# A change to a kernel

A Trainium2 kernel in raw Bass. Each change is traced through the code before it is run; then its result is given, and at the end why.

## The inputs

From the reference program:

~~~python
D_MODEL = 1024
BATCH = 1
SEQ = 512
DEPTH = 1
DEC_BATCH = 8
DEC_SEQ = 8
PAST_LEN = 4096
PAGE_SIZE = 128
RET_HEADS = 4
RET_DK = 128
RET_DV = 128
GLA_HEADS = 4
GLA_DK = 64
GLA_DV = 128
GLA_GATE_RANK = 16
GLA_GATE_NORM = 16.0
CHUNK = 64
ROPE_BASE = 10000.0
N_EXPERTS = 64
TOP_K = 8
N_GROUPS = 8
TOPK_GROUPS = 4
EXPERT_FF = 256
SHARED_FF = 256
ROUTED_SCALE = 2.5
MOE_BLOCK = 128
EPS = 1e-6
RET_QK_W = RET_HEADS * RET_DK
RET_V_W = RET_HEADS * RET_DV
GLA_QK_W = GLA_HEADS * GLA_DK
GLA_V_W = GLA_HEADS * GLA_DV
MIX_W = RET_V_W + GLA_V_W
IN_WIDTHS = (RET_QK_W, RET_QK_W, RET_V_W, RET_V_W,
             GLA_QK_W, GLA_QK_W, GLA_V_W, GLA_V_W, GLA_GATE_RANK)
IN_W = sum(IN_WIDTHS)
IN_SPLITS = tuple(int(s) for s in np.cumsum(IN_WIDTHS)[:-1])
kernel_name = "hybrid_retention_gla_moe_step"
_drawn_inputs = setup_inputs
def setup_inputs(seed: int = 0) -> dict:
    key = jax.random.key(seed)
    ks = jax.random.split(key, 32)
    f32 = jnp.float32
    def nrm(k, shape, scale):
        return jax.random.normal(k, shape, f32) * scale
    L = DEPTH
    D = D_MODEL
    return {
        "x_prompt": nrm(ks[0], (BATCH, SEQ, D), 1.0),
        "x_sample": nrm(ks[1], (DEC_BATCH, DEC_SEQ, D), 1.0),
        "state_ret": nrm(ks[2], (L, DEC_BATCH, RET_HEADS, RET_DK, RET_DV), 0.5),
        "state_gla": nrm(ks[3], (L, DEC_BATCH, GLA_HEADS, GLA_DK, GLA_DV), 1.0),
        "c_prompt": nrm(ks[4], (BATCH, D), 1.0),
        "c_sample": nrm(ks[5], (DEC_BATCH, D), 1.0),
        "w_ada": nrm(ks[6], (L, D, 6 * D), 0.2 * D ** -0.5),
        "b_ada": nrm(ks[7], (L, 6 * D), 0.02),
        "norm_pre_mix": 1.0 + nrm(ks[8], (L, D), 0.05),
        "norm_post_mix": 1.0 + nrm(ks[9], (L, D), 0.05),
        "norm_pre_ffn": 1.0 + nrm(ks[10], (L, D), 0.05),
        "norm_post_ffn": 1.0 + nrm(ks[11], (L, D), 0.05),
        "w_in": nrm(ks[12], (L, D, IN_W), D ** -0.5),
        "gla_gate_up": nrm(ks[13], (L, GLA_GATE_RANK, GLA_QK_W), GLA_GATE_RANK ** -0.5),
        "gla_gate_bias": nrm(ks[14], (L, GLA_QK_W), 0.1),
        "ret_norm_w": 1.0 + nrm(ks[15], (L, RET_HEADS, RET_DV), 0.05),
        "ret_norm_b": nrm(ks[16], (L, RET_HEADS, RET_DV), 0.02),
        "gla_norm_w": 1.0 + nrm(ks[17], (L, GLA_HEADS, GLA_DV), 0.05),
        "w_out": nrm(ks[18], (L, MIX_W, D), MIX_W ** -0.5),
        "w_router": nrm(ks[19], (L, D, N_EXPERTS), D ** -0.5),
        "router_bias": nrm(ks[20], (L, N_EXPERTS), 0.01),
        "w_exp_gate": nrm(ks[21], (L, N_EXPERTS, D, EXPERT_FF), D ** -0.5),
        "w_exp_up": nrm(ks[22], (L, N_EXPERTS, D, EXPERT_FF), D ** -0.5),
        "w_exp_down": nrm(ks[23], (L, N_EXPERTS, EXPERT_FF, D), EXPERT_FF ** -0.5),
        "w_sh_gate": nrm(ks[24], (L, D, SHARED_FF), D ** -0.5),
        "w_sh_up": nrm(ks[25], (L, D, SHARED_FF), D ** -0.5),
        "w_sh_down": nrm(ks[26], (L, SHARED_FF, D), SHARED_FF ** -0.5),
    }
def setup_inputs(seed=0):
    import zlib
    import numpy as np
    out = dict(_drawn_inputs(seed))
    spreads = {}
    factors = {'norm_post_mix': 6.328,
     'norm_pre_ffn': 2.808,
     'norm_post_ffn': 8.0,
     'ret_norm_w': 6.888,
     'ret_norm_b': 8.0,
     'gla_norm_w': 5.802}
    for name, (base, spread) in spreads.items():
        noise = np.random.default_rng([zlib.crc32(name.encode()), seed]).standard_normal(out[name].shape)
        drawn = base * np.exp(spread * noise) if base else spread * noise
        out[name] = jnp.asarray(drawn.astype(out[name].dtype))
    for name, factor in factors.items():
        out[name] = (out[name] * factor).astype(out[name].dtype)
    return out
~~~

## The kernel

This version passes the check below. Parts that the changes do not touch are left out, as marked.

~~~python
import concourse.bass as bass
from concourse import mybir
from concourse.alu_op_type import AluOpType as ALU
from contextlib import ExitStack
import numpy as np
F32 = mybir.dt.float32
F32R = mybir.dt.float32r
BF16 = mybir.dt.bfloat16
I32 = mybir.dt.int32
U32 = mybir.dt.uint32
ACT = mybir.ActivationFunctionType
AX = mybir.AxisListType
P = 128
D = 1024
KT = D // P
SEQ, SB, SS = 512, 8, 8
NS = SB * SS
N = SEQ + NS
PT = SEQ // P
NT = PT + 1
# ... lines 21 to 24 left out
NCH = SEQ // CH
# ... lines 26 to 32 left out
IN_W = C_GA + RANK
# ... lines 34 to 40 left out
CG = 32
# ... lines 42 to 45 left out
MAXC = -(-N // T)
MAX_BLOCKS = E + N * TOPK // T
MIN_BLOCKS = E
ECOL = E + 1
U = 4
# ... lines 51 to 57 left out
LAST_ORDER = (2, 0, 1, 4, 3)
HALF = D // 2
# ... lines 60 to 66 left out
for _n, _w in [("ident", P), ("selp", P), ("sum4", NS), ("ones", P), ("before", P), ("maskg", P), ("gmid", P), ("gcum", P), ("gend", P),
               ("gmid_s", NS), ("gcum_s", NS), ("gend_s", NS), ("maskg_s", NS), ("chunk", 2), ("chunk_s", SB),
               ("dret", H * SEQ), ("dret_s", H * NS), ("cos", NT * 64), ("sin", NT * 64), ("kpow", NT * H),
# ... lines 70 to 78 left out
ST0 = HT0 + KT * N
# ... lines 80 to 82 left out
W_COLS = (2 * KT * FF, FK * D)
def _constants():
# ... lines 85 to 107 left out
    j, t = np.arange(P)[:, None], np.arange(SEQ)[None, :]
# ... lines 109 to 115 left out
    pos = np.concatenate([np.arange(SEQ), np.tile(PAST + np.arange(SS), SB), np.zeros(P - NS)]).astype(np.float32)
# ... lines 117 to 121 left out
    for h, g in enumerate(GAMMA):
        for n in range(PT):
            kp[:, n, h] = np.float64(g) ** (SEQ - 1 - (n * P + i)) * scale
# ... lines 125 to 139 left out
def hybrid_step(nc, x_prompt, x_sample, state_ret, state_gla, c_prompt, c_sample, w_ada, b_ada, norm_pre_mix,
                norm_post_mix, norm_pre_ffn, norm_post_ffn, w_in, gla_gate_up, gla_gate_bias, ret_norm_w,
                ret_norm_b, gla_norm_w, w_out, w_router, router_bias, w_exp_gate, w_exp_up, w_exp_down, w_sh_gate,
                w_sh_up, w_sh_down, consts, w_ada_first, y_prompt, y_sample, ret_p, gla_p, ret_s, gla_s, mod_rows, h2_rows, expert_rows, kept_rows, gate_rows):
    ctx = ExitStack()
    with ctx:
        def sb(name, shape, dt=F32):
            return ctx.enter_context(nc.sbuf_tensor(name, shape, dt))
        def sem(name):
            return ctx.enter_context(nc.semaphore(name))
# ... lines 150 to 152 left out
        GW = 300
        NG = IN_W // GW
        hT_hi = over_arena("hT_hi", HT0, [P, KT, N])
        hT_lo = over_arena("hT_lo", MOD0, [P, KT, SEQ])
        hT_full = over_arena("hT_full", MOD0, [P, KT, SEQ], F32)
        hT_sample = over_arena("hT_sample", MOD0 + KT * SEQ, [P, KT, 2 * NS])
# ... lines 159 to 164 left out
        gu_hi = [over_arena(f"gu_hi{n}", at, [P, 2, SPLIT, FF]) for n, at in enumerate((WORK0 + W_COLS[0] + W_COLS[1], HT0))]
        gu_lo = [over_arena(f"gu_lo{n}", at, [P, 2, KT, FF]) for n, at in enumerate(GU_AT)]
        w_gu = [over_arena(f"w_gu{n}", at, [P, 2, KT, FF], F32) for n, at in enumerate(GU_AT)]
# ... lines 168 to 175 left out
        arena = ctx.enter_context(nc.sbuf_tensor("arena", [P, ARENA_W], F32))
# ... lines 177 to 191 left out
        hT = region(HT0, KT, N)
# ... lines 193 to 195 left out
        xT = region(PROJ0 + 3 * KT * 512, KT, N)
        mod1 = [region(PROJ0 + 3 * KT * 512 + KT * N + n * 512, 512) for n in range(2)]
        assert 3 * KT * 512 + KT * N + 2 * 512 <= NT * IN_W
# ... lines 199 to 201 left out
        w_mod2 = [region(at, 4, 512) for at in (MOD0 + 2 * D, MOD0 + 4 * D, HT0, HT0 + 4 * N)]
# ... lines 203 to 211 left out
        assert WORK0 + 3 * KT * GW == WORK0 + 7200 and 4800 + D <= 6 * D and KT * (SEQ + 2 * NS) == 5 * D
# ... lines 213 to 230 left out
        qkT = region(HT0, 2 * H, N)
# ... lines 232 to 248 left out
        gaT = region(WORK0 + 9344, N, rows=RANK)
# ... lines 250 to 254 left out
        x1 = region(PROJ0, NT, D)
        shared = region(PROJ0 + 5 * D, NT, D)
# ... lines 257 to 265 left out
        def small(*dims, rows=P):
            at = small_at[0]
            small_at[0] += int(np.prod(dims))
            assert small_at[0] <= _consts["dret"][0] + H * SEQ
# ... lines 270 to 290 left out
        sh_actT = [region(HB0 + 2 * D + t * FF, FK, P) for t in range(PT)] + [region(HB0 - 2 * T, FK, NS)]
        assert HB0 + 2 * D + PT * FF <= WORK0 and (NT + 2) * FF <= HB0 - XT0
        chunk_at = sb("chunk_at", [P, MAXC])
        chunks_used = sb("chunks_used", [E, MAXC])
        info = sb("info", [P, 2, NT * INFO], BF16)
        slot_info_kept = sb("slot_info_kept", [P, INFO * (MAX_BLOCKS + U)])
        token_idx = sb("token_idx", [P, U], I32)
        row_idx = sb("row_idx", [P, U], I32)
        slot_w = sb("slot_w", [P, U])
        COLS = [D] * PT + [HALF]
        ranks_low = [region(a, 4, COLS[t]) for t, a in enumerate((GU_AT[0], GU_AT[1], GU_AT[2], GU_AT[0], WORK0 + W_COLS[0]))]
        ranks_mid = [region(a, 2, COLS[t]) for t, a in enumerate((HT0, XT0, WORK0 + W_COLS[0] + W_COLS[1], ST0 + D, XT0 + 2 * D))]
        ranks_high = [region(a, 2, COLS[t]) for t, a in enumerate((ST0 + W_COLS[0], MOD0, MOD0 + 2 * D, _consts["dret"][0], HB0))]
        ffn_sum = [region(a, COLS[t]) for t, a in enumerate((HB0 + 2 * D, POS0, _consts["dret_s"][0], WORK0, ST0))]
        shared_again = [shared[:, t] for t in range(PT)] + [region(PROJ0 + 9 * D, HALF)]
        x1_again = [x1[:, t] for t in range(PT)] + [region(PROJ0 + 4 * D, HALF)]
        assert 2 * D + D <= HB0 - XT0
        assert HB0 + 3 * D <= WORK0 and POS0 + D <= XT0
        sq2 = region(WORK0 + 8 * D, D)
        bcg2 = [region(WORK0 + W_COLS[0] + W_COLS[1] + 2 * SPLIT * FF, D), region(HT0 + 2 * SPLIT * FF, HALF)]
# ... lines 311 to 318 stand in the diff
        s_ada = sem("w_ada_used")
        s_silu = sem("cond_silu")
        s_cT = sem("condT_psum")
        s_cTs = sem("condT_ready")
        s_mod = sem("mod_psum")
        s_mod_ev = sem("mod_rows_ready")
        s_fold = sem("mod_folded")
        s_mod_T = sem("mod_columns_psum")
        s_x = [sem("x_in0"), sem("x_in1")]
        s_ss = sem("square_sum")
        s_rs = sem("rstd_ready")
# ... lines 330 to 348 stand in the diff
        s_rot = sem("rotated")
        s_rtr = sem("qk_transposed")
        s_qkT = sem("qkT_ready")
        s_ks = sem("k_scaled")
        s_sc = sem("ret_scores")
        s_p = sem("ret_probs")
        s_ro = sem("ret_out_psum")
        s_roe = sem("ret_out_ready")
        s_rsc = sem("ret_s_scores")
        s_rp = sem("ret_s_probs_and_v_by_seq")
        s_rso = sem("ret_s_out")
        s_rsoe = sem("ret_s_out_ready")
        s_rkv = sem("ret_kv")
        s_rkve = sem("ret_kv_added")
        s_rst = sem("ret_state_psum")
        s_rste = sem("ret_state_ready")
        s_gat = sem("gaT_psum")
        s_gate = sem("gaT_ready")
        s_z = sem("gate_psum")
        s_ze = sem("gate_logits")
# ... lines 369 to 415 left out
        s_sy = sem("shared_psum_and_tail_sums")
# ... lines 417 to 438 left out
        s_ya = sem("y_rows_ready")
# ... lines 440 to 443 left out
        s_pulse = sem("gpsimd_pulse")
        s_sq = sem("head_squares_ready")
        s_rowtile = sem("row_tile_changed")
        s_yb = [sem(f"rank_rows_in{t}") for t in range(NT)]
        s_add = sem("combined")
        s_q3 = sem("ffn_square_sum")
        s_r3 = sem("ffn_rstd")
        s_fin = sem("out_ready")
        s_out = sem("outputs_stored")
        GS_BANK, GO_BANK = (5, 0), (7, 1)
        D_BANK, END_BANK = 7, 1
        SY_BANK = (0, 2)
        SGU_BANK = (5, 3)
        RT_BANK = (4, 4, 4, 2, 4)
        SHT_BANK = (6, 7, 6, 6, 5)
        GKV_BANK = (6, 6, 6, 6, 6, 5, 5, 5)
        def gla_sample_out(h):
            return ps[h // 2 * NS:(h // 2 + 1) * NS, GO_BANK[h % 2], h * DV:(h + 1) * DV]
        ON_PE = (2, 0, 1, 3)
        SUM_BANK = {2: 4, 0: 6, 1: 0, 3: 2}
# ... lines 464 to 469 stand in the diff
        def last_turn(eng):
            return eng.value_load(tab[0:1, 3, 0:1], min_val=-(-MIN_BLOCKS // U) - 1, max_val=-(-MAX_BLOCKS // U) - 1)
        @block.sync
        def _(sp):
            sp.dma_start(cond[0:1, :], c_prompt[:, :]).then_inc(s_cond, 16)
            sp.dma_start(cond[1:NCOND, :], c_sample[:, :]).then_inc(s_cond, 16)
            sp.dma_start(arena[:, 0:FIRST_W], consts[:, 0:FIRST_W]).then_inc(s_const, 16)
            def load_mod1(c):
                sp.dma_start(w_mod1[c % 3].rearrange("p k n -> p (k n)"), w_ada_first[c]).then_inc(s_wada[c], 16)
            def load_win(g):
                sp.dma_start(w_in_buf, win[:, :, bass.ds(g * GW, GW)]).then_inc(s_win, 16)
            for t in range(2):
                sp.dma_start(x_tile[t], tok_rows(x_prompt, x_sample, t)).then_inc(s_x[t], 16)
            sp.dma_start(x_pair, x_prompt[0, 2 * P:4 * P, :].rearrange("(t p) d -> p t d", p=P)).then_inc(s_fx, 16)
            sp.dma_start(x_tile[PT][0:NS], tok_rows(x_prompt, x_sample, PT)).then_inc(s_rows, 16)
            sp.dma_start(first_rows.rearrange("p a k -> p (a k)"), norm_pre_mix[:, :]).then_inc(s_rows, 16)
            load_mod1(0)
            win = w_in[0].rearrange("(k p) n -> p k n", p=P)
            load_win(0)
            load_mod1(1)
# ... lines 490 to 497 left out
            sp.dma_start(arena[:, FIRST_W:CONST_W], consts[:, FIRST_W:CONST_W]).then_inc(s_const, 16)
# ... lines 499 to 502 left out
            with sp.Fori(2, NG) as g:
                sp.wait_ge(s_wlo, g)
                load_win(g)
            sp.wait_ge(s_pj, NG * NT)
            sp.dma_start(s0_ret, state_ret[0].rearrange("b h d v -> d b h v")).then_inc(s_st, 16)
# ... lines 508 to 545 left out
            sp.dma_start(ret_p[0, 0].rearrange("h d v -> d h v"), ret_out).then_inc(s_st, 16)
            store_ret_state(H - 1)
            for n, w in enumerate((ret_norm_w, ret_norm_b, gla_norm_w)):
# ... lines 549 to 551 left out
            sp.wait_ge(s_st, 16 * 2)
# ... lines 553 to 573 left out
            for c in range(2):
                gates = mod_row[1, 1:NCOND, 2 + c].unsqueeze(1).broadcast_to([SB, SS, 512])
                sp.dma_start(gate_rows.rearrange("(b s) (c n) -> b s c n", s=SS, c=2)[:, :, c], gates).then_inc(s_bcg, 16)
# ... lines 577 to 586 left out
            for n, w in enumerate((w_sh_gate, w_sh_up)):
# ... lines 588 to 591 left out
            for b in range(SB):
                sp.dma_start(bc2_sample[b * SS:(b + 1) * SS].rearrange("p a (c n) -> p (a c) n", n=512),
                             mod_all[1 + b:2 + b, 0:6].broadcast_to([SS, 6, 512])).then_inc(s_bcg, 16)
# ... lines 595 to 605 left out
            def kept(first, buf):
                yield kept_rows[first:first + SEQ, :].rearrange("(t p) d -> p t d", p=P), buf[:, 0:PT]
                yield kept_rows[first + SEQ:first + N, :], buf[0:NS, PT]
# ... lines 609 to 624 left out
            for rows, buf in kept(0, x1):
                sp.dma_start(rows, buf).then_inc(s_mst, 16)
            sp.wait_ge(s_wo, NT + 1)
            for n, w in enumerate((w_exp_gate, w_exp_up)):
# ... lines 629 to 631 left out
            sp.wait_ge(s_out, 16 * 3 * H)
            load_gate_up(1, 1, False)
            load_down(1, 1, False)
            sp.wait_ge(s_mst, 32 + 32)
            load_gate_up(2, 2, False)
            sp.wait_ge(s_sye, NT)
            for rows, buf in kept(N, shared):
                sp.dma_start(rows, buf).then_inc(s_mst, 16)
            sp.wait_ge(s_mst, 32 + 64)
            load_gate_up(3, 3, False)
            sp.dma_start(bcg2[0].rearrange("p (c n) -> p c n", n=512), mod_row[1, 0:1, 2:4].broadcast_to([P, 2, 512])).then_inc(s_bcg, 16)
            sp.wait_ge(s_bcg, 16 * (SB + 2))
            sp.dma_start(bcg2[1], gate_rows.rearrange("t (c n) -> (t c) n", c=2)).then_inc(s_bcg, 16)
            last = last_turn(sp)
            with sp.Fori(0, last) as i:
                for b in range(U):
                    load_gate_up(i * U + (U + b), b, True)
                    load_down(i * U + (b + RING), (b + RING) % U, True)
            by_rank = expert_rows.rearrange("(k n) d -> n k d", n=N)
            by_rank_halves = expert_rows.rearrange("(k n) (c d) -> (n c) k d", n=N, c=2)
# ... lines 652 to 660 stand in the diff
            for t in range(3):
                sp.wait_ge(s_gu, last * U + (t + 1))
                rank_rows(ranks_low[t], 0, 4, t)
# ... lines 664 to 670 stand in the diff
            for t in LAST_ORDER:
                sp.wait_ge(s_yb[t], 16)
                if t == 3:
# ... lines 674 to 685 stand in the diff
                sp.dma_start(out, ranks_high[t][:, 1]).then_inc(s_out, 16)
            sp.wait_ge(s_out, 16 * (3 * H + NT))
        @block.gpsimd
        def _(g):
            steps = [0]
            def step(ins):
                steps[0] += 1
                ins.then_inc(s_g, 1)
                g.wait_ge(s_g, steps[0])
            g.sem_inc(s_free, 1)
            step(g.memset(minus_half[:, :], -0.5))
            def inverse_root(out, total, cols, width, ready):
                step(g.tensor_scalar(out, total, 1.0 / width, EPS, ALU.mult, ALU.add))
                g.tensor_tensor(out, out, minus_half[0:out.shape[0], 0:cols], ALU.pow).then_inc(ready, 1)
            for t in range(NT):
                R = ROWS[t]
                g.wait_ge(s_ss, t + 1)
                inverse_root(rstd[0:R, 0, t:t + 1], ss[0:R, 0, t:t + 1], 1, D, s_rs)
            for t in range(NT):
                R = ROWS[t]
# ... lines 706 to 715 left out
            last_gather = g.to_reg(N - 1)
            last_scatter = g.to_reg(N * TOPK - 1)
# ... lines 718 to 725 left out
            def scatter(j, b):
                g.wait_ge(s_ya, j + 2)
# ... lines 728 to 749 left out
            last = last_turn(g)
            turn(0, False, True)
            with g.Fori(1, last) as i:
                turn(i, False)
            turn(last, True)
            g.wait_ge(s_ys[U - 1], 16 * last + 16)
            g.sem_inc(s_tick, 1)
            for n, t in enumerate(LAST_ORDER):
# ... lines 758 to 760 left out
        def _(a):
            steps = [0]
            def step(ins):
                steps[0] += 1
                ins.then_inc(s_a, 1)
                a.wait_ge(s_a, steps[0])
            def high_part(g, b):
                a.wait_ge(s_win, 16 * g + 16)
# ... lines 769 to 772 left out
            a.sem_inc(s_ya, 1)
            a.wait_ge(s_cond, 32)
            a.activation(cond, cond, ACT.Silu).then_inc(s_silu, 1)
            def square(t):
# ... lines 777 to 779 left out
                elif t < PT:
                    a.wait_ge(s_fx, 16)
# ... lines 782 to 796 left out
            def hT_high_part(c):
# ... lines 798 to 801 left out
                for k in (2 * c, 2 * c + 1):
                    a.activation(hT_hi[:, k, 0:SEQ], xT[:, k, 0:SEQ], ACT.Identity, scale=scale1[:, k, 0:1], bias=shift1[:, k, 0:1]).then_inc(s_hT, 1)
# ... lines 804 to 824 left out
            with a.Fori(1, NG // 2) as i:
# ... lines 826 to 828 left out
            projected(NG - 1)
# ... lines 830 to 836 left out
            def decays(t):
# ... lines 838 to 846 left out
                nc_, to = (2, dec[:, :, 2 * t:2 * t + 2]) if t < PT else (SB, dec_s)
                a.activation(to, end[:, GK_W:GK_W + nc_ * HP].rearrange("p (h c) -> p h c", h=HP), ACT.Exp).then_inc(s_gxe, 1)
            a.wait_ge(s_ze, 3)
            parts = ((softplus[:, 0:PT], z_buf[:, 0:PT]), (softplus[0:NS, PT], z_buf[0:NS, PT]))
            for to, z in parts:
                step(a.activation(to, z, ACT.Abs))
            for to, z in parts:
                step(a.activation(to, to, ACT.Exp, scale=-1.0))
            for to, z in parts:
                a.activation(to, to, ACT.Ln, bias=1.0).then_inc(s_l, 1)
# ... lines 857 to 922 left out
            def x1_squares(t):
# ... lines 924 to 926 left out
                a.activation(sq_junk2[0:R], x1[0:R, t], ACT.Square, accum_out=ss[0:R, 2, t:t + 1]).then_inc(s_q2, 1)
# ... lines 928 to 951 left out
            def shared_out(t):
                R = ROWS[t]
                a.wait_ge(s_sy, t + 1)
                if t == PT:
                    a.wait_ge(s_sy, NT + 1)
                    for half in range(2):
                        o = a.activation(shared[0:R, t, half * 512:half * 512 + 512], ps[half * NS:(half + 1) * NS, SY_BANK[t % 2] + half], ACT.Copy)
                    o.then_inc(s_sye, 1)
                    return
                a.activation(shared[0:R, t].rearrange("p (c n) -> p c n", c=2), ps[0:R, SY_BANK[t % 2]:SY_BANK[t % 2] + 2],
# ... lines 962 to 1019 left out
            down_high(0, 0, 1)
            gate_up_high(2, 2, 0, 1)
            def turn(i, is_last):
                for b in range(U):
                    if not is_last or b + 1 < U:
                        silu(i * U + (b + 1), b + 1)
                    if not is_last or b + 2 < U:
                        x_high(i * U + (b + 2), b + 2)
                        gate_up_high(i * U + (b + 2), b + 2, 1, i + ((b + 2) // U + 1))
                    if not is_last or b + 1 < U:
                        down_high(i * U + (b + 1), b + 1, i + ((b + 1) // U + 1))
                        act_T_high(i * U + (b + 1), b + 1)
                    a.wait_ge(s_y, i * U + (b + 1))
                    a.wait_ge(s_wt, i * (2 * U) + (2 * b + 2))
                    a.wait_ge(s_free, i * U + (b + 1))
                    a.activation(y_rows[0:T, b % 2].rearrange("p (c n) -> p c n", c=2), ps[0:T, 2:4], ACT.Copy,
                                 scale=slot_w[0:T, b:b + 1]).then_inc(s_ya, 1)
                    if not is_last or b + 3 < U:
                        gate_up_high(i * U + (b + 3), b + 3, 0, i + ((b + 3) // U + 1))
            last = last_turn(a)
            with a.Fori(0, last) as i:
# ... lines 1041 to 1047 stand in the diff
                    a.wait_ge(s_sy, PAIRED)
                    o = a.activation(ss[:, 3, t:t + 1], ps[:, PAIR_BANK, 0:1], ACT.Copy)
                o.then_inc(s_q3, 1)
                a.wait_ge(s_q3, n + 1)
        @block.vector
        def _(v):
            steps = [0]
            def step(ins):
                steps[0] += 1
                ins.then_inc(s_v, 1)
                v.wait_ge(s_v, steps[0])
            def mark(ins, s, k):
                ins.then_inc(s, 1)
                v.wait_ge(s, k)
            def x_scaled(t):
                R = ROWS[t]
                v.wait_ge(s_rs, t + 1)
                v.tensor_scalar(x_tile[t][0:R], x_tile[t][0:R], rstd[0:R, 0, t:t + 1], None, ALU.mult).then_inc(s_h, 1)
            def xT_second_half(t):
                R = ROWS[t]
# ... lines 1068 to 1070 left out
            def mod1_fold(c):
# ... lines 1072 to 1078 left out
                mark(v.scalar_tensor_tensor(out=scale1[:, ks], in0=scale1[:, ks], scalar=1.0, in1=wide(2), op0=ALU.add, op1=ALU.mult), s_fold, c + 1)
            def hT_low_part(c):
# ... lines 1081 to 1084 left out
                for k in (2 * c, 2 * c + 1):
                    o = v.tensor_scalar(hT_full[:, k], xT[:, k, 0:SEQ], scale1[:, k, 0:1], shift1[:, k, 0:1], ALU.mult, ALU.add)
                step(o)
                v.wait_ge(s_hT, NT + 2 * c + 2)
                v.tensor_tensor(hT_lo[:, ks], hT_full[:, ks], hT_hi[:, ks, 0:SEQ].bitcast(F32), ALU.subtract).then_inc(s_hTl, 1)
                h = xT[:, ks, SEQ:N]
# ... lines 1091 to 1099 left out
            def sample_projected(g):
                v.wait_ge(s_pj, g * NT + NT)
                to = proj[0:NS, PT, bass.ds(g * GW, GW)]
                v.tensor_copy(to, ps[0:NS, PT, 0:GW]).then_inc(s_pjh, 1)
                v.wait_ge(s_pjh, g + 1)
                v.tensor_tensor(to, to, ps[NS:2 * NS, PT, 0:GW], ALU.add).then_inc(s_pjs, 1)
# ... lines 1106 to 1124 left out
            v.wait_ge(s_const, 32)
            def mod_fold(g):
                v.wait_ge(s_mod, NC1 + g + 1)
                v.wait_ge(s_rows, 16 * (12 + H))
                first, last = slice(0, 2 * CG), slice(2 * CG, P)
                step(v.scalar_tensor_tensor(out=mod2[first, g], in0=ps[first, MOD2_BANK], scalar=float(g), in1=mod2[first, g], op0=ALU.add, op1=ALU.mult))
                if g == 0:
                    mark(v.tensor_copy(mod2[last, g], ps[last, MOD2_BANK]), s_fold, NC1 + 1)
                else:
                    mark(v.scalar_tensor_tensor(out=mod2[last, g], in0=ps[last, MOD2_BANK], scalar=0.0, in1=mod2[last, g], op0=ALU.add, op1=ALU.mult), s_fold, NC1 + 2)
            def rotate(t):
# ... lines 1136 to 1141 left out
                for n, (x, f) in enumerate(((lo, c), (hi, s), (lo, s), (hi, c))):
                    step(v.tensor_tensor(r4[n], x, f, ALU.mult))
                step(v.tensor_tensor(lo, r4[0], r4[1], ALU.subtract))
                mark(v.tensor_tensor(hi, r4[2], r4[3], ALU.add), s_rot, t + 1)
# ... lines 1146 to 1149 left out
            for g in range(6, NG):
# ... lines 1151 to 1156 left out
            for g in range(NG - 2, NG):
                sample_projected(g)
            v.wait_ge(s_pj_ev, (NG + 1) * PT)
            v.wait_ge(s_pjs, NG + 1)
            v.wait_ge(s_small, 16 * 4)
            for t in range(NT):
# ... lines 1163 to 1166 left out
                mark(v.tensor_tensor(kk, kk, kp, ALU.mult), s_ks, t + 1)
            v.wait_ge(s_gat, 1)
            step(v.tensor_copy(gaT[:, 0:SEQ], ps[0:RANK, 7, 0:SEQ]))
            mark(v.tensor_copy(gaT[:, SEQ:N], ps[0:RANK, 6, 0:NS]), s_gate, 1)
# ... lines 1171 to 1182 left out
            def gate_qk(t):
# ... lines 1184 to 1190 left out
                mark(v.tensor_tensor(k, k, ex[0:R, 1], ALU.mult), s_gm, t + 1)
            for h in range(H):
                for J in range(PT):
                    n = SEQ - J * P
# ... lines 1195 to 1197 left out
                    mark(v.tensor_tensor(pr[:, h % 2, PR_OFF[J]:PR_OFF[J] + n], ps[:, 4 + J % 2, 0:n],
                                         K("dret")[:, h * SEQ:h * SEQ + n], ALU.mult), s_p, PT * h + J + 1)
# ... lines 1200 to 1207 left out
                step(v.tensor_tensor(qg_r, qkT[:, 2 * h, SEQ:N], K("qpow_s")[:, h * NS:(h + 1) * NS], ALU.mult))
                step(v.tensor_tensor(qm_r, qg_r.unsqueeze(1).broadcast_to([P, SB, NS]),
                                     K("seq_cols").rearrange("p (b n) -> p b n", b=SB), ALU.mult))
                mark(v.tensor_tensor(pr_s, ps[0:NS, 2, DV:DV + NS], K("dret_s", NS)[:, h * NS:(h + 1) * NS], ALU.mult), s_rp, 2 * h + 1)
                mark(v.tensor_tensor(v_by_seq,
# ... lines 1213 to 1220 left out
                if h == 0:
                    v.wait_ge(s_st, 16)
                for half in range(2):
                    v.wait_ge(s_rkv, 2 * h + half + 1)
                    st = s0_ret[:, half * 4:half * 4 + 4, h, :]
                    mark(v.scalar_tensor_tensor(out=st, in0=st, scalar=float(np.float32(GAMMA[h] ** SS)),
# ... lines 1227 to 1230 left out
            def centre(t):
# ... lines 1232 to 1235 left out
                mark(v.tensor_tensor(o, o, head_mu[0:R].unsqueeze(2).broadcast_to([R, H, DV]), ALU.subtract), s_nq, t + 1)
            def head_squares(t):
                R = ROWS[t]
                v.wait_ge(s_sq, t + 1)
                mark(v.tensor_reduce(head_ss[0:R, t], proj[0:R, t, C_RK:C_RK + 2 * RET_W].rearrange("p (h v) -> p h v", h=2 * H), AX.X, ALU.add), s_nv, t + 1)
            def heads(t):
# ... lines 1242 to 1245 left out
                for n, (at, gate) in enumerate(((C_RQ, C_RG), (C_GO, C_GG))):
# ... lines 1247 to 1253 left out
                    else:
                        mark(v.tensor_tensor(o, o, proj[0:R, t, gate:gate + RET_W], ALU.mult), s_nd, t + 1)
            def v_of_state(i):
# ... lines 1257 to 1259 left out
                mark(v.tensor_tensor(v_by_seq_g, proj[0:NS, PT, C_GV + h * DV:C_GV + (h + 1) * DV].unsqueeze(1).broadcast_to([NS, SB // 2, DV]),
                                     K("seq_rows", NS)[:, half * 4:half * 4 + 4].unsqueeze(2).broadcast_to([NS, SB // 2, DV]), ALU.mult), s_gvs, i + 1)
            def state_step(i):
# ... lines 1263 to 1267 left out
                mark(v.tensor_tensor(st, st, ps[rows, GKV_BANK[i]].rearrange("p (b v) -> p b v", b=4), ALU.add), s_gkve, i + 1)
# ... lines 1269 to 1271 left out
            for t in range(NT):
# ... lines 1273 to 1275 left out
                if t == PT:
                    v.wait_ge(s_gte, 2 * NT)
                    for hp in range(HP):
                        mark(v.tensor_tensor(qm_g[:, hp], glT[:, 2, hp, 0:NS].unsqueeze(1).broadcast_to([P, SB, NS]),
# ... lines 1280 to 1282 left out
                for odd in range(2):
# ... lines 1284 to 1286 left out
                    if odd:
                        mark(o, s_gp, t + 1)
# ... lines 1289 to 1292 left out
                if t < PT:
                    v.wait_ge(s_kv, t + 1)
                    for c in range(2):
# ... lines 1296 to 1300 left out
                        mark(o, s_sg, n + 1)
# ... lines 1302 to 1315 left out
            for c, name in enumerate(("tok_high", "tok_low")):
# ... lines 1317 to 1320 left out
            def residual(t):
                R = ROWS[t]
                rows = bc2 if t < PT else bc2_sample
                if t == PT:
                    v.wait_ge(s_bcg, 16 * (SB + 2))
                v.wait_ge(s_r1, t + 1)
                v.wait_ge(s_x[t % 2], 16 * (t // 2 + 2))
                if t < PT:
                    step(v.scalar_tensor_tensor(out=x1[0:R, t].rearrange("p (c n) -> p c n", c=2),
                                                in0=ps[0:R, 2 * (t % 2):2 * (t % 2) + 2], scalar=rstd[0:R, 1, t:t + 1],
                                                in1=rows[0:R, 0].rearrange("p (c n) -> p c n", c=2), op0=ALU.mult, op1=ALU.mult))
                else:
                    for half in range(2):
                        c = slice(half * 512, half * 512 + 512)
                        step(v.scalar_tensor_tensor(out=x1[0:R, t, c], in0=ps[half * NS:(half + 1) * NS, half], scalar=rstd[0:R, 1, t:t + 1],
                                                    in1=rows[0:R, 0, c], op0=ALU.mult, op1=ALU.mult))
                mark(v.tensor_tensor(x1[0:R, t], x1[0:R, t], x_buf[0:R, t % 2], ALU.add), s_x1, t + 1)
            def second_norm(t):
# ... lines 1339 to 1345 left out
                step(v.scalar_tensor_tensor(out=tmp, in0=x1[0:R, t], scalar=rstd[0:R, 2, t:t + 1], in1=rows[0:R, 2],
                                            op0=ALU.mult, op1=ALU.mult))
                mark(v.tensor_tensor(h2_buf[0:R, t % 2].rearrange("q (k p) -> q k p", k=KT),
                                     tmp.rearrange("q (p k) -> q k p", k=KT),
                                     rows[0:R, 1].rearrange("q (p k) -> q k p", k=KT), ALU.add), s_h2, t + 1)
            def shared_act(t):
# ... lines 1352 to 1354 left out
                mark(v.tensor_tensor(sh_act[0:R, t].rearrange("q (k p) -> q k p", k=FK),
                                     sh_silu[0:R, t % 2].rearrange("q (p k) -> q k p", k=FK),
                                     ps[up, SGU_BANK[t % 2], FF:2 * FF].rearrange("q (p k) -> q k p", k=FK), ALU.mult), s_sm, t + 1)
            def route(t):
# ... lines 1359 to 1382 left out
                mark(v.tensor_scalar(inf[0:R, 0:E, t, 2], sel2[0:R], -1.0, None, ALU.add), s_tk, t + 1)
# ... lines 1384 to 1414 left out
            mark(v.tensor_scalar(nb, nb, 1.0, None, ALU.add), s_blk, 1)
# ... lines 1416 to 1421 left out
            mark(v.tensor_scalar(in_reach[:, :], K("count", E), blocks_e[:, 2:3], None, ALU.is_ge), s_blk, 2)
# ... lines 1423 to 1438 left out
            mark(v.tensor_copy(tab[:, 3, 0:1], rowf[:, 4, 0:1]), s_tab, 1)
# ... lines 1440 to 1458 left out
            def row_and_weight(j, b):
# ... lines 1460 to 1462 left out
                v.scalar_tensor_tensor(out=row_idx[0:T, b:b + 1], in0=slot_info_kept[0:T, bass.ds(at + 2, 1)], scalar=float(N),
# ... lines 1464 to 1504 left out
            act_T(0, 0)
            down_low(0, 0)
            gate_up_low(2, 2, 0)
            def turn(i, is_last):
                for b in range(U):
                    if not is_last or b + AHEAD < U:
                        at = slot_at(i * U + (b + AHEAD))
                    if not is_last or b + 1 < U:
                        act(i * U + (b + 1), b + 1)
                    if not is_last or b + AHEAD < U:
                        slots(b + AHEAD, *at)
                    if not is_last or b + 2 < U:
                        x_low(i * U + (b + 2), b + 2)
                        gate_up_low(i * U + (b + 2), b + 2, 1)
                    if not is_last or b + 1 < U:
                        down_low(i * U + (b + 1), b + 1)
                        act_T(i * U + (b + 1), b + 1)
                        row_and_weight(i * U + (b + 1), (b + 1) % U)
                    if not is_last or b + AHEAD < U:
                        slot_info(i * U + (b + AHEAD), (b + AHEAD) % U)
# ... lines 1525 to 1558 stand in the diff
                turn(i, False)
            turn(last, True)
            halves = ident.rearrange("p (t c) -> p t c", c=2)
# ... lines 1562 to 1572 stand in the diff
                    high_ranks(n + 1, LAST_ORDER[n + 1])
                normalised(n, t)
        @block.tensor
        def _(pe):
            pe.wait_ge(s_const, 16)
            pe.wait_ge(s_silu, 1)
            for k in range(KT):
                o = pe.transpose(ps[:, 7, k * NCOND:(k + 1) * NCOND], cond[:, k * P:(k + 1) * P], ident[0:NCOND, 0:NCOND])
            o.then_inc(s_cT, 1)
            pe.wait_ge(s_cTs, 1)
            def mod1_product(c):
                pe.wait_ge(s_wada[c], 16)
                if c >= 2:
                    pe.wait_ge(s_mod_ev, c - 1)
                for k in range(KT):
                    q = k % 4
                    o = pe.matmul(ps[q * CG:(q + 1) * CG, 5 + c % 2], condT_wide[:, k, :], w_mod1[c % 3][:, k], start=(k < 4), stop=(k >= 4))
                o.then_inc(s_mod, 1)
            def mod1_columns(c):
                pe.wait_ge(s_mod_ev, c + 1)
# ... lines 1593 to 1596 left out
            def transpose_rows(src, t, banks, done, free, ahead, base=0):
                R = ROWS[t]
                for half in range(2):
# ... lines 1600 to 1605 left out
                    o.then_inc(done, 1)
# ... lines 1607 to 1616 left out
            def project_first(c):
                for k in (2 * c, 2 * c + 1):
                    pe.wait_ge(s_hT, NT + 2 * c + 2)
                    pe.wait_ge(s_hTl, NT + 2 * c + 1)
                    for t in range(PT):
                        cols = slice(t * P, (t + 1) * P)
                        for n, (x, w) in enumerate(((hT_hi, w_hi[0]), (hT_hi, w_lo[0]), (hT_lo, w_hi[0]))):
# ... lines 1624 to 1627 left out
                    for n, w in enumerate((w_hi[0], w_lo[0])):
# ... lines 1629 to 1631 left out
            def project(g, b, t):
                if t == PT:
                    pe.wait_ge(s_pjs, g + 1)
                    for k in range(KT):
                        for n, w in enumerate((w_hi[b], w_lo[b])):
# ... lines 1637 to 1641 left out
                for k in range(KT):
                    for n, (x, w) in enumerate(((hT_hi, w_hi[b]), (hT_hi, w_lo[b]), (hT_lo, w_hi[b]))):
# ... lines 1644 to 1664 left out
            with pe.Fori(1, NG // 2) as i:
# ... lines 1666 to 1686 left out
            pe.wait_ge(s_const, 32)
            pe.wait_ge(s_pj_ev, (NG + 1) * PT)
            pe.wait_ge(s_pjs, NG + 1)
# ... lines 1690 to 1721 left out
            for h in range(H):
                for J in range(PT):
                    n = SEQ - J * P
# ... lines 1725 to 1728 left out
                    pe.matmul(ps[:, 4 + J % 2, 0:n], qkT[:, 2 * h + 1, J * P:(J + 1) * P], qkT[:, 2 * h, J * P:SEQ],
# ... lines 1730 to 1733 left out
                pe.matmul(ps[0:NS, 2, DV:DV + NS], qkT[:, 2 * h + 1, SEQ:N], qkT[:, 2 * h, SEQ:N], start=True, stop=True).then_inc(s_rsc, 1)
# ... lines 1735 to 1753 left out
                if h == 0:
                    pe.wait_ge(s_st, 16)
# ... lines 1756 to 1780 left out
            def gla_transposed(t):
# ... lines 1782 to 1785 left out
                for n in range(2):
                    if t:
                        pe.wait_ge(s_gte, 2 * (t - 1) + n + 1)
                    for w, src in enumerate((proj[0:R, t, C_GQ:C_GQ + GK_W], proj[0:R, t, C_GK:C_GK + GK_W], gated[t][0:R, 0])):
# ... lines 1790 to 1857 left out
            def out_half(t, half):
# ... lines 1859 to 1864 left out
                for n, k in enumerate(OUT_ORDER):
# ... lines 1866 to 1871 left out
            def out_sample():
                pe.wait_ge(s_x1, PT - 1)
                for k in range(KT):
                    for half in range(2):
                        o = pe.matmul(ps[half * NS:(half + 1) * NS, half], hT[:, k, SEQ:N],
# ... lines 1877 to 1895 left out
            def shared_gate_up(t):
# ... lines 1897 to 1899 left out
                for k in range(KT):
                    if t < PT:
                        o = pe.matmul(ps[0:R, SGU_BANK[t % 2]], hT[:, k, t * P:t * P + R], w_sh[:, k], start=(k == 0), stop=(k == KT - 1))
                    else:
                        for n in range(2):
                            o = pe.matmul(ps[n * NS:(n + 1) * NS, SGU_BANK[t % 2], n * FF:(n + 1) * FF], hT[:, k, SEQ:N], w_sh[:, k, n * FF:(n + 1) * FF],
# ... lines 1906 to 1919 left out
            def shared_down(t):
# ... lines 1921 to 1924 left out
                if t == PT:
                    for k in range(FK):
                        for half in range(2):
                            o = pe.matmul(ps[half * NS:(half + 1) * NS, SY_BANK[t % 2] + half], sh_actT[t][:, k, 0:R],
                                          w_sh_down_buf[:, k, half * 512:half * 512 + 512], start=(k == 0), stop=(k == FK - 1))
                            if k == FK - 1:
                                o.then_inc(s_sy, 1)
# ... lines 1932 to 1936 left out
                o.then_inc(s_sy, 1)
# ... lines 1938 to 2037 left out
            def down_mm(j, b):
# ... lines 2039 to 2041 left out
                pe.wait_ge(s_ya, j + 1)
                for half in range(2):
                    for k in range(FK):
                        for n, (x, w) in enumerate(((actT_hi, down_hi), (actT_hi, down_lo), (actT_lo, down_hi))):
# ... lines 2046 to 2062 left out
            pe.wait_ge(s_sye, NT)
            gate_up_mm(0, 0)
            slot_info(U, U)
            act_transposed(0, 0)
            def turn(i, is_last):
                for b in range(U):
                    if not is_last or b + 1 < U:
                        gate_up_mm(i * U + (b + 1), b + 1)
                    if not is_last or b + 2 < U:
                        x_transposed(i, b + 2)
                    down_mm(i * U + b, b)
                    if not is_last or b + 1 < U:
                        act_transposed(i * U + (b + 1), b + 1)
                    if not is_last or b + AHEAD < U:
                        slot_info(i * U + (b + AHEAD), b + AHEAD)
            last = last_turn(pe)
            with pe.Fori(0, last) as i:
                turn(i, False)
            turn(last, True)
            def add_rows(t, row, start, stop):
# ... lines 2083 to 2099 stand in the diff
    from concourse.bass_utils import run_bass_kernel_spmd
    nc = bacc.Bacc("TRN2", target_bir_lowering=False, num_devices=1)
    names = ["x_prompt", "x_sample", "state_ret", "state_gla", "c_prompt", "c_sample", "w_ada", "b_ada", "norm_pre_mix",
             "norm_post_mix", "norm_pre_ffn", "norm_post_ffn", "w_in", "gla_gate_up", "gla_gate_bias", "ret_norm_w",
             "ret_norm_b", "gla_norm_w", "w_out", "w_router", "router_bias", "w_exp_gate", "w_exp_up", "w_exp_down",
             "w_sh_gate", "w_sh_up", "w_sh_down"]
    arrays, args = {}, []
    for name in names:
        arrays["in_" + name] = np.ascontiguousarray(inputs[name])
    first = [inputs["b_ada"][0, 0:D], inputs["b_ada"][0, D:2 * D], inputs["norm_pre_mix"][0]]
    arrays["in_norm_pre_mix"] = np.ascontiguousarray(np.concatenate([np.asarray(a).reshape(KT, P).T for a in first], 1))
    parts = np.asarray(inputs["w_ada"])[0, :, 0:2 * D].reshape(KT, P, 2, KT // 2, 2 * P)
    arrays["in_w_ada_first"] = np.ascontiguousarray(parts.transpose(3, 1, 0, 2, 4)).reshape(KT // 2, P, KT * 512)
    arrays["in_consts"] = _constants()
    for name in names + ["consts", "w_ada_first"]:
        a = arrays["in_" + name]
        args.append(nc.dram_tensor("in_" + name, a.shape, mybir.dt.from_np(a.dtype), kind="ExternalInput").ap())
    outs = [("y_prompt", (1, SEQ, D)), ("y_sample", (SB, SS, D)), ("ret_prompt", (1, 1, H, DK, DV)),
            ("gla_prompt", (1, 1, H, GK, DV)), ("ret_sample", (1, SB, H, DK, DV)), ("gla_sample", (1, SB, H, GK, DV))]
    for name, shape in outs:
        args.append(nc.dram_tensor("out_" + name, shape, F32, kind="ExternalOutput").ap())
    args.append(nc.dram_tensor("mod_rows", (2 * P, 512), F32, kind="Internal").ap())
    args.append(nc.dram_tensor("h2_rows", (N, D), F32, kind="Internal").ap())
    args.append(nc.dram_tensor("expert_rows", (N * TOPK, D), F32, kind="Internal").ap())
    args.append(nc.dram_tensor("kept_rows", (2 * N, D), F32, kind="Internal").ap())
# ... lines 2125 to 2128 left out
~~~

## The check

Each version is built for the chip and then run in the instruction-level simulator with its race detector on. The run must end, and the outputs must be finite and agree with the reference within bounds. A version can fail by a data race, a semaphore race, a deadlock, NaN or inf, wrong values, a read of memory that it has not written, or a refusal by the build. The simulator fills memory that was never written with NaN and refuses most reads of bytes that still belong to an earlier tile.

## Change 1, to the kernel above

~~~diff
--- before.py
+++ after.py
@@ -311,8 +311,8 @@
         assert WORK0 + W_COLS[0] + W_COLS[1] + 2 * SPLIT * FF + D <= HT0 and HT0 + 2 * SPLIT * FF + D <= ST0
         ps = ctx.enter_context(nc.psum_tensor("ps", [P, 8, 512], F32))
         xT_ps = ps[:, 4:6, :].rearrange("p b (q n) -> p (b q) n", n=XQ)[:, :, 0:T]
-        s_const = sem("consts_in")
-        s_cond = sem("cond_in")
+        s_const = sem("consts_and_residual_rows_of_tile_one_in")
+        s_cond = sem("cond_and_residual_rows_of_tile_zero_in")
         s_rows = sem("rows_first_sample_rows_and_gla_state_in")
         s_small = sem("small_in")
         s_wada = [sem(f"w_ada_in{n}") for n in range(4)]
@@ -330,19 +330,19 @@
         s_h = sem("x_rows_scaled")
         s_tr = sem("x_transposed")
         s_hT = sem("xT_first_half_and_hT_ready")
-        s_win = sem("w_in_in")
+        s_win = sem("w_in_and_residual_rows_of_tile_three_in")
         s_whi = sem("w_in_high_ready")
         s_wlo = sem("w_in_low_ready")
         s_hTl = sem("xT_second_half_and_hT_low_ready")
         s_mst = sem("mod_rows_stored")
         s_bc2 = sem("modulation_again_in")
         s_bcg = sem("sample_modulation_last_gate_and_shared_rows_in")
-        s_fx = sem("x_tiles_two_three_and_residual_rows_in")
+        s_fx = sem("x_tiles_two_three_and_residual_rows_of_sample_tile_in")
         s_pj = sem("proj_psum")
         s_pj_ev = sem("proj_prompt_ready")
         s_pjh = sem("proj_sample_half_ready")
         s_pjs = sem("proj_sample_ready")
-        s_st = sem("ret_state_in_and_prompt_state_out")
+        s_st = sem("ret_state_in_prompt_state_out_and_residual_rows_of_tile_two_in")
         s_v = sem("vector_step")
         s_a = sem("scalar_step")
         s_g = sem("gpsimd_step")
@@ -464,6 +464,8 @@
         PAIR_BANK = SUM_BANK[2]
         pairs = K("selp")
         PAIRED = NT + 1 + len(ON_PE) + 1
+        MIDDLE_DONE = 2 * NT + 1
+        X1_IN, X1_BASE = (s_cond, s_const, s_st, s_win, s_fx), (32, 32, 32, 16 * NG, 16)
         block = ctx.enter_context(nc.Block())
         def tok_rows(a_prompt, a_sample, t):
             return a_prompt[0, t * P:(t + 1) * P, :] if t < PT else a_sample.rearrange("b s d -> (b s) d")
@@ -652,9 +654,13 @@
             def rank_rows(to, first, k, t):
                 rows = by_rank[t * P:t * P + P, first:first + k] if t < PT else by_rank_halves[2 * SEQ:2 * N, first:first + k]
                 sp.dma_start(to[:, 0:k], rows).then_inc(s_yb[t], 16)
-            def kept_again(first, buf, sample, s):
-                sp.dma_start(buf[:, 0:PT], kept_rows[first:first + SEQ, :].rearrange("(t p) d -> p t d", p=P)).then_inc(s, 16)
-                sp.dma_start(sample, kept_rows[first + SEQ:first + N, :].rearrange("t (c n) -> (t c) n", c=2)).then_inc(s, 16)
+            def kept_sample(to, first, s):
+                sp.dma_start(to, kept_rows[first + SEQ:first + N, :].rearrange("t (c n) -> (t c) n", c=2)).then_inc(s, 16)
+            def residual_rows(t):
+                if t < PT:
+                    sp.dma_start(x1_again[t], kept_rows[t * P:t * P + P, :]).then_inc(X1_IN[t], 16)
+                else:
+                    kept_sample(x1_again[t], 0, X1_IN[t])
             load_down(last * U + RING, RING, True)
             load_down(last * U + 3, 3, True)
             sp.wait_ge(s_free, last * U + 2)
@@ -664,7 +670,8 @@
             sp.wait_ge(s_dlo, last * U + 3)
             rank_rows(ranks_low[PT], 0, 4, PT)
             sp.wait_ge(s_gu, last * U + 4)
-            kept_again(N, shared, shared_again[PT], s_bcg)
+            sp.dma_start(shared[:, 0:PT], kept_rows[N:N + SEQ, :].rearrange("(t p) d -> p t d", p=P)).then_inc(s_bcg, 16)
+            kept_sample(shared_again[PT], N, s_bcg)
             sp.wait_ge(s_add, 1)
             rank_rows(ranks_low[3], 0, 4, 3)
             sp.wait_ge(s_free, last * U + 4)
@@ -674,12 +681,15 @@
                     sp.wait_ge(s_add, 2)
                 rank_rows(ranks_mid[t], 4, 2, t)
             sp.wait_ge(s_add, 3)
-            kept_again(0, x1, x1_again[PT], s_fx)
             sp.wait_ge(s_y, last * U + U)
             sp.wait_ge(s_tick, 1)
-            for t in LAST_ORDER:
+            for n, t in enumerate(LAST_ORDER):
                 sp.wait_ge(s_yb[t], 32)
                 rank_rows(ranks_high[t], 6, 2, t)
+                if n in (1, 2):
+                    residual_rows(LAST_ORDER[n - 1])
+            for t in LAST_ORDER[2:]:
+                residual_rows(t)
             for n, t in enumerate(LAST_ORDER):
                 sp.wait_ge(s_fin, n + 1)
                 out = tok_rows(y_prompt, y_sample, t) if t < PT else y_sample.rearrange("b s (c n) -> (b s c) n", c=2)
@@ -1041,7 +1051,7 @@
                 turn(i, False)
             turn(last, True)
             for n, t in enumerate(LAST_ORDER):
-                a.wait_ge(s_add, 2 * NT + n + 1)
+                a.wait_ge(s_add, MIDDLE_DONE + n + 1)
                 o = a.activation(sq2[:, 0:COLS[t]], ranks_high[t][:, 0], ACT.Square, accum_out=ss[:, 3, t:t + 1])
                 if t == PT:
                     o.then_inc(s_ssi, 1)
@@ -1525,34 +1535,36 @@
                     if not is_last or b + 3 < U:
                         gate_up_low(i * U + (b + 3), b + 3, 0)
                     if is_last:
-                        for t in ((), (0,), (1, 2), (3, 4))[b]:
+                        for t in ((), (0,), (1, 2), (PT,))[b]:
                             low_ranks(t)
             def low_ranks(t):
                 y = ranks_low[t]
                 v.wait_ge(s_yb[t], 16)
                 step(v.tensor_tensor(y[:, 0:2], y[:, 0:2], y[:, 2:4], ALU.add))
-                mark(v.tensor_tensor(ffn_sum[t], y[:, 0], y[:, 1], ALU.add), s_add, t + 1)
-            def product_sum(t, done):
-                to = ffn_sum[t].rearrange("p (c n) -> p c n", c=2)
-                v.wait_ge(s_sy, NT + 1 + ON_PE.index(t) + 1)
-                mark(v.tensor_tensor(to, to, ps[:, SUM_BANK[t]:SUM_BANK[t] + 2], ALU.add), s_add, done)
+                mark(v.tensor_tensor(ffn_sum[t], y[:, 0], y[:, 1], ALU.add), s_add, (0, 1, 2, PT, 3).index(t) + 1)
+            def add_shared(t, done):
+                mark(v.tensor_tensor(ffn_sum[t], ffn_sum[t], shared_again[t], ALU.add), s_add, done)
             def middle_ranks(t, done):
                 y, to = ranks_mid[t], ffn_sum[t]
-                step(v.tensor_tensor(to, to, shared_again[t], ALU.add))
                 v.wait_ge(s_yb[t], 32)
                 step(v.tensor_tensor(y[:, 0], y[:, 0], y[:, 1], ALU.add))
                 mark(v.tensor_tensor(to, to, y[:, 0], ALU.add), s_add, done)
             def high_ranks(n, t):
                 y = ranks_high[t]
                 v.wait_ge(s_yb[t], 48)
+                if t < PT:
+                    v.wait_ge(s_sy, NT + 1 + ON_PE.index(t) + 1)
+                    to = y[:, 0].rearrange("p (c n) -> p c n", c=2)
+                    mark(v.tensor_tensor(to, to, ps[:, SUM_BANK[t]:SUM_BANK[t] + 2], ALU.add), s_add, MIDDLE_DONE + n + 1)
+                    return
                 step(v.tensor_tensor(y[:, 0], y[:, 0], y[:, 1], ALU.add))
-                mark(v.tensor_tensor(y[:, 0], y[:, 0], ffn_sum[t], ALU.add), s_add, 2 * NT + n + 1)
+                mark(v.tensor_tensor(y[:, 0], y[:, 0], ffn_sum[t], ALU.add), s_add, MIDDLE_DONE + n + 1)
             def normalised(n, t):
                 y = ranks_high[t]
                 v.wait_ge(s_r3, n + 1)
                 step(v.scalar_tensor_tensor(out=y[:, 1], in0=y[:, 0], scalar=rstd[:, 3, t:t + 1], in1=bcg2[t // PT],
                                             op0=ALU.mult, op1=ALU.mult))
-                v.wait_ge(s_fx, 48)
+                v.wait_ge(X1_IN[t], X1_BASE[t] + 16)
                 mark(v.tensor_tensor(y[:, 1], y[:, 1], x1_again[t], ALU.add), s_fin, n + 1)
             last = last_turn(v)
             with v.Fori(0, last) as i:
@@ -1562,11 +1574,11 @@
             step(v.tensor_tensor(pairs.rearrange("p (t c) -> p t c", c=2), halves[:, :, 0:1].broadcast_to([P, NS, 2]),
                                  halves[:, :, 1:2].broadcast_to([P, NS, 2]), ALU.add))
             v.wait_ge(s_bcg, 16 * (SB + 2 + 2 + 2))
-            for n, t in enumerate(LAST_ORDER):
-                if t in ON_PE:
-                    product_sum(t, NT + n + 1)
-                else:
-                    middle_ranks(t, NT + n + 1)
+            for n, t in enumerate(LAST_ORDER[:-1]):
+                add_shared(t, NT + n)
+            low_ranks(LAST_ORDER[-1])
+            add_shared(LAST_ORDER[-1], 2 * NT)
+            middle_ranks(PT, MIDDLE_DONE)
             high_ranks(0, LAST_ORDER[0])
             for n, t in enumerate(LAST_ORDER):
                 if n + 1 < NT:
@@ -2083,17 +2095,24 @@
                 for half in range(2):
                     o = pe.matmul(ps[:, SUM_BANK[t] + half], ident, row[:, half * 512:half * 512 + 512], start=start, stop=stop)
                 return o
-            pe.wait_ge(s_bcg, 16 * (SB + 2 + 2 + 2))
-            for t in ON_PE:
-                if SUM_BANK[t] == 2:
-                    pe.wait_ge(s_ya, last * U + (U + 1))
-                add_rows(t, shared[:, t], True, False)
-            for t in ON_PE:
+            def add_middle(t):
                 pe.wait_ge(s_yb[t], 32)
                 add_rows(t, ranks_mid[t][:, 0], False, False)
-                add_rows(t, ranks_mid[t][:, 1], False, True).then_inc(s_sy, 1)
+                add_rows(t, ranks_mid[t][:, 1], False, False)
+            for n, t in enumerate(ON_PE[:-1]):
+                pe.wait_ge(s_add, NT + n)
+                add_rows(t, ffn_sum[t], True, False)
+            for t in ON_PE[:-1]:
+                add_middle(t)
+            pe.wait_ge(s_add, 2 * NT)
+            pe.wait_ge(s_ya, last * U + (U + 1))
+            add_rows(ON_PE[-1], ffn_sum[ON_PE[-1]], True, False)
+            add_middle(ON_PE[-1])
+            for t in ON_PE:
+                pe.wait_ge(s_yb[t], 48)
+                add_rows(t, ranks_high[t][:, 1], False, True).then_inc(s_sy, 1)
             pe.wait_ge(s_ssi, NT + 1)
-            pe.wait_ge(s_add, NT + 1)
+            pe.wait_ge(s_add, MIDDLE_DONE + 1)
             pe.matmul(ps[:, PAIR_BANK, 0:1], pairs, ss[:, 3, PT:NT], start=True, stop=True).then_inc(s_sy, 1)
 def kernel(**inputs):
     import concourse.bacc as bacc
~~~

### Trace

1. The diff, hunk by hunk.
 - Semaphore names: comments only; `s_const`, `s_cond`, `s_win`, `s_fx`, `s_st` get a second use.
 - `MIDDLE_DONE = 2 * NT + 1` = 11; `X1_IN`, `X1_BASE` name a semaphore and a base count per tile.
 - sync: `kept_again` is split into `kept_sample` and `residual_rows(t)`, which loads `x1_again[t]` on `X1_IN[t]`.
 - sync: the shared reload on `s_bcg` is written out; the x1 reload moves in among the `ranks_high` loads.
 - scalar: the square waits on `s_add` >= 11 + n + 1.
 - vector: the last turn does low ranks of 0, 1, 2, 4 only; `low_ranks` takes its `s_add` target from `(0, 1, 2, PT, 3)`; `product_sum` goes, `add_shared` comes; `high_ranks` reads PSUM for prompt tiles; `normalised` waits on `X1_IN[t]`.
 - vector tail: four `add_shared`, then `low_ranks(3)`, `add_shared(3)`, `middle_ranks(4)`.
 - tensor: sums `ffn_sum`, two middle rows and one high row per prompt tile in `SUM_BANK`.

2. The counts behind `X1_BASE`. `s_cond` has two loads: 32. `s_const` has FIRST_W and the rest: 32. `s_win` has NG loads: 16·NG. `s_fx` has `x_pair`: 16. `s_st` has the `s0_ret` load and the `ret_p` store, and sync itself waits for `16 * 2`: 32. Each then gets 16 from one DMA, and `normalised` waits for base + 16. Earlier waits on these semaphores ask for at most the base and concern increments long landed. No early pass is visible, though some lines of sync are left out.

3. `s_bcg`: gate_rows 2, sample modulation SB, `bcg2` 2, shared 2 make SB + 6. The vector wait is `16 * (SB + 2 + 2 + 2)`. It agrees.

4. PE order against PSUM. PE waits `s_add` >= 5, 6, 7 before starting tiles 2, 0, 1 in banks 4-5, 6-7, 0-1. `s_add` = 5 is reached only after the vector stream has finished its last turn. The old wait on `s_bcg` came through `s_gu` >= last·U + 4, and the new one is later. Banks 2-3 (tile 3) wait on `s_ya` >= last·U + U + 1, after the last `y_rows` copy. For its tile's sum each bank is started once with `True` and stopped at the high row, and the groups of the four tiles stay in separate banks.

5. Does PE read finished `ffn_sum` rows? For tile 2, `add_shared(2, 5)` marks 5 and PE waits `NT + 0` = 5. Tiles 0 and 1 use 6 and 7. Tile 3 waits `2 * NT` = 10. `s_add` must be counted in the vector stream's order to judge these.

6. Run `s_add` by hand. The last turn: b = 1 does tile 0, target index 0 + 1 = 1; b = 2 does tiles 1 and 2, targets 2 and 3; b = 3 does PT, index 3 + 1 = 4. The count is 4. The tail: `add_shared(t, NT + n)` for tiles 2, 0, 1, 4 with targets 5, 6, 7, 8. The count is 8. Then `low_ranks(LAST_ORDER[-1])` is `low_ranks(3)`: `index(3)` = 4, so the target is 5. Its increment is the ninth.

7. What does that target do? `mark` is `ins.then_inc(s, 1)` followed by `v.wait_ge(s, k)`. With k = 5 and `s_add` already at 8, the wait is met before the instruction has completed. Every other mark here has a target equal to its own count: 1 to 4, 5 to 8, then 10 and 11. Only this one is stale: 5 where its own increment brings 9.

8. Does the next instruction depend on it? `low_ranks(3)` ends with `v.tensor_tensor(ffn_sum[t], y[:, 0], y[:, 1], ALU.add)`, which writes `ffn_sum[3]`, at WORK0, 1024 columns. The next vector instruction is `add_shared(3, 10)`: `v.tensor_tensor(ffn_sum[t], ffn_sum[t], shared_again[t], ALU.add)`. It reads and rewrites the same bytes. Between them stands only the satisfied wait for 5. `step` uses `s_v` and covers only the first addition of `low_ranks`, not the second.

9. Could queue order on the Vector engine save it? The Trainium skill, on VectorE, says the pipeline drain does not make a same-engine read after write safe: with no semaphore between two consecutive operations, the tail of a tile just written was read stale. An intervening operation or a semaphore removes this; neither is present. The kernel follows that rule itself, with a `step`, a `mark` or another wait between dependent operations. So a read after write, and a write after write, on `ffn_sum[3]` stand unordered on every run.

10. Could the later wait hide it? `add_shared(3, 10)` waits for 10 after it has issued, which protects PE and `middle_ranks`. It does not protect its own read. PE's wait for 10 needs both increments, so no second unordered reader arises.

11. The remaining places. `high_ranks` for tile 2 waits `s_sy` >= 6 + 1, tile 0 >= 8, tile 1 >= 9, tile 3 >= 10; PE increments in the order 2, 0, 1, 3 after `NT + 1`. One PSUM input and one SBUF input is legal for VectorE. PE's read of `ranks_high[t][:, 1]` ends before that `s_sy`, so `normalised` may overwrite `y[:, 1]`.

12. The pair product in bank 4 waits `s_add` >= 12, which is `high_ranks(0, 2)` having read banks 4-5. `high_ranks` marks 12 to 16, and the scalar engine waits 12 + n. These agree.

13. Deadlock: `low_ranks(3)` needs `s_yb[3]` >= 16, issued after `s_add` >= 1. Sync's other waits are for 2 and 3, all met in the last turn. `residual_rows(2)` comes after the high rows of tile 0 are issued and depends on no vector mark beyond 3. No cycle appears. The four gpsimd lines after `for n, t in enumerate(LAST_ORDER):` are left out.

14. Weighing: the counts, banks and reload semaphores hold. The stale target 5 in `low_ranks(3)` leaves two successive vector instructions on `ffn_sum[3]` with nothing ordering them, whatever the schedule. The race detector should report it before any value is compared; wrong values would be the secondary form. The forecast is a data race on `ffn_sum[3]`.

Verdict before the run: it fails with a data race (chance of passing: 5 in 100).

### Result

The version failed with a data race.

~~~text
RaceCondition: Single-core race (core 0)
READ(arena) without proper synchronization with prior op WRITE(arena) which is DVE instruction #1292, but this READ is only synchronized with DVE instructions through #1291.
Prior Instruction I-3468 : DVE TensorTensor wait:S[vector_step]>=312 out=[dt.float32@arena_set+29552:[[51056, 128], [1, 1024]]] in=[dt.float32@arena_set+29552:[[51056, 128], [1, 1024]], dt.float32@arena_set+30576:[[51056, 128], [1, 1024]]] op=AluOpType.add  update:S[combined]++1
Current Instruction I-3470 : DVE TensorTensor wait:S[combined]>=5 out=[dt.float32@arena_set+29552:[[51056, 128], [1, 1024]]] in=[dt.float32@arena_set+29552:[[51056, 128], [1, 1024]], dt.float32@arena_set+19744:[[51056, 128], [1, 1024]]] op=AluOpType.add  update:S[combined]++1
~~~

## Trying a fix

Steps 6 to 8 found it: I-3468 is the second addition of `low_ranks(3)`, DVE #1292 writing `ffn_sum[3]`; I-3470 is `add_shared(3, 10)`, held only by `S[combined]>=5`. A repair must make the mark wait for 9, its own count, leaving tiles 0, 1, 2 and PT unchanged.

~~~diff
--- before.py
+++ after.py
@@ -1542,5 +1542,5 @@
                 v.wait_ge(s_yb[t], 16)
                 step(v.tensor_tensor(y[:, 0:2], y[:, 0:2], y[:, 2:4], ALU.add))
-                mark(v.tensor_tensor(ffn_sum[t], y[:, 0], y[:, 1], ALU.add), s_add, (0, 1, 2, PT, 3).index(t) + 1)
+                mark(v.tensor_tensor(ffn_sum[t], y[:, 0], y[:, 1], ALU.add), s_add, (1, 2, 3, 2 * NT - 1, NT - 1)[t])
             def add_shared(t, done):
                 mark(v.tensor_tensor(ffn_sum[t], ffn_sum[t], shared_again[t], ALU.add), s_add, done)
~~~

The `s_add` targets now run 1 to 4 in the last turn, 5 to 8 for the early `add_shared` calls, then 9, 10 and 11, each equal to its own increment. The wait for 9 needs only the vector's own addition, so it cannot deadlock. The risk is a fault hidden behind the first: an overlap of the later reloads with arena bytes whose offsets are left out, or a changed semaphore's other uses. The printed orders give no sign of one, so a pass is likely. Chance of passing: 86 in 100.

The patched version passed the check.

The pass confirms the one-line cure: the wait for 9 now orders `low_ranks(3)` before `add_shared(3, 10)`, and no further fault showed under the check (the patched version was not run on a chip). It orders only that pair, in which the second addition needs the first, so no useful overlap and no part of the change is given up. The printed lines show no other mark to mend. The try's "must" is too strict: any placement in which a wait or an explicit drain shows the second addition complete before `add_shared(3, 10)` starts would also order the pair, such as calling `low_ranks(3)` before the other tail additions and renumbering their targets and PE's waits on `s_add`.

## Why change 1 failed

The deciding rule is the one on the Trainium skill's VectorE page: the pipeline drain does not make a same-engine read after write safe, so `mark` orders two dependent additions only when its target counts its own increment. Before the change the tiles were summed in the order 0, 1, 2, 3, 4, and the target `t + 1` matched each count.

The page's measured stale reads are of a `[P,1]` scalar and of the tail of a tile just written. Whether a whole-tile read in the writer's order would go wrong on a chip stays unclear (not run).

The trace in hindsight. The forecast was right. Steps 6 to 8 decided it, and they hold.

Step 10 is false in "which protects PE and `middle_ranks`". The only call is `middle_ranks(PT, MIDDLE_DONE)`, which uses `ffn_sum[4]`; the mark that guards it is `add_shared(4, 8)`. The wait for 10 covers `ffn_sum[3]`, which only PE uses next. Step 13 miscounts in "four gpsimd lines": the marker leaves out lines 758 to 760, which are three lines. Step 1 is false in "get a second use" for two semaphores: `s_fx` already counted the residual rows through `kept_again(0, x1, x1_again[PT], s_fx)`, and `s_st` already counted a load and a store, so its new use is a third. Its line on the x1 reload is too broad: only the rows of tiles 2 and 0 are loaded among the `ranks_high` loads, and those of tiles 1, 4 and 3 come after the last of them.

Step 2 rested partly on left-out lines: one of the `s_win` loads is not printed. The patched version, whose only difference is this target, passed, so nothing that steps 2 to 5 and 11 to 13 examined holds a further fault that the check finds. The wrong values that step 14 names as a secondary form were not seen in a run.

To carry over. When a call that marks a shared counting semaphore moves later in a stream, recount every increment before it on that semaphore. A wait target below the instruction's own count can be met by earlier increments alone, so that wait does not order the next instruction that reads its output.
